# A change to a kernel

A Trainium2 kernel in raw Bass. Each change is traced through the code before it is run; then its result is given, and at the end why.

## The inputs

From the reference program:

~~~python
D_MODEL = 1024
BATCH = 1
SEQ = 256
DEPTH = 2
N_MIXERS = 2
N_A = (DEPTH + 1) // N_MIXERS
N_B = DEPTH // N_MIXERS
S5_WIDTH = D_MODEL
S5_GROUP = 16
S5_GROUPS = S5_WIDTH // S5_GROUP
S5_STATE = 64
S5_CHUNK = 128
S5_DT_MIN = 1e-3
S5_DT_MAX = 1e-1
N_HEADS = 8
HEAD_DIM = D_MODEL // N_HEADS
ATTN_WIDTH = N_HEADS * HEAD_DIM
MOBA_BLOCK = 256
MOBA_TOPK = 3
Q_BLOCK = 128
ROPE_THETA = 500000.0
ROT_DIM = HEAD_DIM // 4
D_FF = 2816
MACARON_WEIGHT = 0.5
EPS = 1e-6
GRID_W = 64
HEAD_DIM_2 = 64
ROPE_THETA_2 = 10000.0
NEG_INF = -1e30
A_HEADS = 8
A_KV_HEADS = 2
B_HEADS = 8
B_BRANCHES = ((128, 1), (512, 4), (2048, 16))
NUM_BUCKETS = 32
REL_MAX_DISTANCE = 1024
C_HEADS = 16
C_Q_RANK = 256
C_KV_RANK = 128
C_NOPE_DIM = 64
C_ROPE_DIM = 32
C_V_DIM = 64
D_FF_2 = 4 * D_MODEL
A_Q_W = A_HEADS * HEAD_DIM_2
A_KV_W = A_KV_HEADS * HEAD_DIM_2
B_W = B_HEADS * HEAD_DIM_2
AB_IN_W = A_Q_W + 2 * A_KV_W + 3 * B_W
AB_OUT_IN = A_Q_W + B_W
C_QK_DIM = C_NOPE_DIM + C_ROPE_DIM
def setup_inputs(seed=0):
    out = dict(first_inputs(seed))
    for name, value in second_inputs(seed + 1).items():
        if name != "x":
            out[name + "_2"] = value
    return out
def setup_inputs(seed=0):
    import zlib
    import numpy as np
    out = dict(_drawn_inputs(seed))
    spreads = {}
    factors = {'ffn_norm': 3.06,
     'mix_norm': 4.856,
     's5_a_re': 8.0,
     'moba_q_norm': 8.0,
     'moba_k_norm': 8.0,
     'norm_mix_g_2': 7.587,
     'norm_mlp_g_2': 2.716,
     'a_q_norm_g_2': 8.0,
     'a_k_norm_g_2': 8.0,
     'rel_bias_2': 3.854,
     'c_q_norm_g_2': 8.0,
     'c_kv_norm_g_2': 8.0,
     'final_norm_g_2': 2.713}
    for name, (base, spread) in spreads.items():
        noise = np.random.default_rng([zlib.crc32(name.encode()), seed]).standard_normal(out[name].shape)
        drawn = base * np.exp(spread * noise) if base else spread * noise
        out[name] = __import__('jax').numpy.asarray(drawn.astype(out[name].dtype))
    for name, factor in factors.items():
        out[name] = (out[name] * factor).astype(out[name].dtype)
    return out
~~~

## The kernel

This version passes the check below. Parts that the changes do not touch are left out, as marked.

~~~python
from contextlib import ExitStack
import numpy as np
import concourse.bass as bass
from concourse import mybir
ALU = mybir.AluOpType
ACT = mybir.ActivationFunctionType
AX = mybir.AxisListType
F32 = mybir.dt.float32
F32R = mybir.dt.float32r
BF16 = mybir.dt.bfloat16
P = 128
T = 256
TT = T // P
D = 1024
KT = D // P
CH = 2048
EPS = 1e-6
NSLOT = 3
FFN_IT = 2816 // (2 * P)
MLP_IT = 4096 // (2 * P)
BODY = 6
NP_S5 = 32
NC = T // 2
NEG = -1e30
PI = 3.1415925
STAGES = [("ffn0", 3 * FFN_IT), ("s5", 12), ("ffn1", 3 * FFN_IT), ("ffn2", 3 * FFN_IT), ("moba", 16),
          ("ffn3", 3 * FFN_IT), ("ab", 13), ("mlp0", 2 * MLP_IT), ("mla", 9), ("mlp1", 2 * MLP_IT)]
FIRST = {}
N_CHUNKS = 0
# ... lines 30 to 32 left out
NORM_OF = {name: k for k, (name, _) in enumerate(STAGES)}
BEFORE = {}
# ... lines 35 to 40 left out
N_NORMS = len(STAGES) + 1
C_GAIN = 0
C_SD = C_GAIN + N_NORMS * KT
C_A = C_SD + KT
C_ID = C_A + 3 * NP_S5
C_RM = C_ID + P
C_RC = C_RM + 2 * TT * 16
C_RA = C_RC + 2 * TT * 16
C_END = C_RA + 2 * TT * 32
G_MQ, G_MK, G_AQ, G_AK, G_CQ, G_CKV, G_END = 0, 128, 256, 320, 384, 640, 768
def build(nc, wstream, xT, params, tgain, s5b, s5c, causal, onehot, logn, relb, out, scratch):
    ctx = ExitStack()
    sems = {}
    def S(name):
        if name not in sems:
            sems[name] = ctx.enter_context(nc.semaphore(name))
        return sems[name]
    at = [16512]
    def sb(name, shape, dt=F32, where=None):
        size = (2 if dt == BF16 else 4) * int(np.prod(shape[1:]))
        off = at[0] if where is None else where
        if where is None:
            at[0] += (size + 31) // 32 * 32
        return nc.alloc_sbuf_tensor_at(name, shape, dt, offset=off)
    with ctx:
# ... lines 66 to 76 left out
        WB = 4 * 2 * NC * 4
# ... lines 78 to 91 left out
        rtok = sb("rtok", [P, TT])
# ... lines 93 to 95 left out
        BT = sb("BT", [P, 32, P])
        CL = sb("CL", [P, 2, 2, NP_S5, 32])
        K0 = sb("K0", [P, KT, P])
        LB = sb("LB", [P, 2, 2, NP_S5, 32])
# ... lines 100 to 114 left out
        tk = [sb(f"tk{b}", [P, TT, 2 * P]) for b in range(2)]
        tsq = [sb(f"tsq{b}", [P, TT, 2 * P]) for b in range(2)]
        tg = sb("tg", [P, G_END])
        tred = [sb(f"tred{b}", [P, TT, 4]) for b in range(2)]
# ... lines 119 to 141 left out
        ps = ctx.enter_context(nc.psum_tensor("ps", [P, 8, 512], F32))
        block = ctx.enter_context(nc.Block())
        ident = par[:, C_ID:C_ID + P]
        def gain(k, j):
            return par[:, C_GAIN + k * KT + j:C_GAIN + k * KT + j + 1]
        def rope(c, n):
            v = par[:, c:c + 2 * TT * n].rearrange("p (a t n) -> p a t n", a=2, t=TT)
            return v[:, 0], v[:, 1]
        def at_iter(base, per, i):
            return base if i is None else i * per + base
# ... lines 152 to 155 left out
        def hid_hi(b):
            return hhi2[:, :, :] if b == 2 else hhi[:, b, :, :]
        def hid_lo(b):
            return hlo2[:, :, :] if b == 2 else hlo[:, b, :, :]
        def bank2(b):
            return ps[:, b, :].rearrange("p (m t) -> p m t", m=2)
        def both(v):
            return v.unsqueeze(1).to_broadcast([P, 2, T])
        def half_bank(b, m):
            return ps[:, b, m * T:(m + 1) * T]
        names = ("dt", "x", "th", "k", "r", "s", "sh", "c", "mag", "lr", "li", "nr", "den", "cr", "ci",
                 "tA", "tB", "mag2", "e2c", "e2s")
        Q = {n: sm[:, i, :] for i, n in enumerate(names)}
        a_re = par[:, C_A:C_A + NP_S5]
        a_im = par[:, C_A + NP_S5:C_A + 2 * NP_S5]
        log_dt = par[:, C_A + 2 * NP_S5:C_A + 3 * NP_S5]
        def row(dst, W=256, norm=None, rope=None, v=None, dup=False, rev=False):
            return dict(dst=dst, W=W, norm=norm, rope=rope, v=v, dup=dup, rev=rev)
        def reversed_tiles(v):
            return v.rearrange("p m (t c) -> p (m t) c", t=TT)[:, :, ::-1]
        RM, RA, RC = (C_RM, 16), (C_RA, 32), (C_RC, 16)
        TOK = {
            "moba": [row(None, v=(0, 256, 256 * q)) for q in range(4)]
            + [row(("q", 2 * q), norm=(2, 128, G_MQ), rope=(0, 2, 128, *RM)) for q in range(4)]
            + [row(("k", 2 * q), norm=(2, 128, G_MK), rope=(0, 2, 128, *RM)) for q in range(4)],
            "ab": [row(("q", 2 * q), norm=(4, 64, G_AQ), rope=(0, 4, 64, *RA)) for q in range(2)]
            + [row(("k", 0), W=128, norm=(2, 64, G_AK), rope=(0, 2, 64, *RA), v=(128, 128, 0), dup=True)]
            + [row(("q", 4 + 2 * q), rev=True) for q in range(2)] + [row(("k", 2 + 2 * q)) for q in range(2)]
            + [row(None, v=(0, 256, 128 + 256 * q)) for q in range(2)],
            "mla": [row(("cq", 0), norm=(1, 256, G_CQ)),
                    row(("ckv", 0), W=160, norm=(1, 128, G_CKV), rope=(128, 1, 32, *RC))],
        }
        for st, rows in TOK.items():
            for q, c in enumerate(rows):
                c["q"] = q
            for kind in ("dst", "norm", "rope"):
                for n, c in enumerate([c for c in rows if c[kind]]):
                    c["n_" + kind] = n
        HEADS = {
            "moba": [dict(q=qT[:, i, :], k=kT[:, i, :], v=128 * i, tile=i, row=0, dv=128, scale=128 ** -0.5,
                          bias="mask") for i in range(8)],
            "ab": [dict(q=qT[64 * (i % 2):64 * (i % 2) + 64, i // 2, :], k=kT[64 * (i % 2):64 * (i % 2) + 64, i // 4, :],
                        v=64 * (i // 4), tile=i // 2, row=64 * (i % 2), dv=64, scale=64 ** -0.5, bias=None)
                   for i in range(8)]
            + [dict(q=qT[64 * (i % 2):64 * (i % 2) + 64, 4 + i // 2, :],
                    k=kT[64 * (i % 2):64 * (i % 2) + 64, 2 + i // 2, :],
                    v=128 + 64 * i, tile=4 + i // 2, row=64 * (i % 2), dv=64, scale=64 ** -0.5, bias=i) for i in range(8)],
            "mla": [dict(q=qT[0:96, i, :], k=kT[0:96, i, :], v=64 * i, tile=i // 2, row=64 * (i % 2), dv=64,
                         scale=96 ** -0.5, bias=None) for i in range(16)],
        }
        for hs in HEADS.values():
            for n, hd in enumerate(hs):
                hd["n_bias"] = sum(x["bias"] is not None for x in hs[:n])
        def rope_steps(eng, chain, x, tmp, cos, sin, half):
            hn = x.shape[2]
            c = cos.unsqueeze(2).to_broadcast([P, TT, hn, half])
            s = sin.unsqueeze(2).to_broadcast([P, TT, hn, half])
            x1, x2 = x[:, :, :, 0:half], x[:, :, :, half:2 * half]
            n = TT * hn * half
            m1 = tmp[:, 0:n].rearrange("p (t h d) -> p t h d", t=TT, h=hn)
            m2 = tmp[:, n:2 * n].rearrange("p (t h d) -> p t h d", t=TT, h=hn)
            chain(eng.tensor_tensor(m1, x1, s, ALU.mult))
            chain(eng.tensor_tensor(m2, x2, s, ALU.mult))
# ... lines 219 to 222 left out
        def tk_ready(st, c):
            if c["rope"]:
                return S(st + "_roped"), c["n_rope"] + 1
            if c["norm"]:
                return S(st + "_normed"), normed_upto(st, c)
            return S(st + "_tk"), 2 * c["n_dst"] + 2
        def evacuated(st, c):
            if c["v"]:
                return S(st + "_evac"), sum(x["v"] is not None for x in TOK[st][:c["q"] + 1])
            return S(st + "_tk"), 2 * c["n_dst"] + 2
        def normed_upto(st, c):
            return sum(TT * x["norm"][0] for x in TOK[st][:c["q"] + 1] if x["norm"])
        def token_major(k):
            return k < len(STAGES) and STAGES[k][0] in TOK
        @block.sync
        def _(sp):
            def load(n, i, slot):
                if i is not None or n >= NSLOT:
                    sp.wait_ge(S("wlo_ready"), at_iter(n - NSLOT + 1, NSLOT, i))
                src = wstream[n] if i is None else wstream[bass.ds(i * NSLOT + n, 1)].rearrange("o p c -> (o p) c")
                sp.dma_start(raw[:, slot, :], src).then_inc(S(f"raw_landed{slot}"), 16)
            sp.dma_start(par[:, :], params).then_inc(S("par_loaded"), 16)
            sp.dma_start(h[:, :, :], xT.rearrange("(k p) t -> p k t", p=P)).then_inc(S("x_loaded"), 16)
# ... lines 246 to 256 left out
        def _(pool):
            n_chain = [0]
            def chain(ins):
                n_chain[0] += 1
                ins.then_inc(S("pool_chain"), 1)
                pool.wait_ge(S("pool_chain"), n_chain[0])
            def norm_scale(k):
                for b in range(4):
                    if k == 0:
                        pool.wait_ge(S("x_loaded"), 16)
                    else:
                        pool.wait_ge(S("h_ready"), 4 * (k - 1) + b + 1)
                    hb = h[:, 2 * b:2 * b + 2, :]
                    chain(pool.tensor_tensor(sq[:, 2 * b:2 * b + 2, :], hb, hb, ALU.mult))
                    if b:
                        chain(pool.tensor_tensor(sq[:, 0:2, :], sq[:, 0:2, :], sq[:, 2 * b:2 * b + 2, :], ALU.add))
                    else:
                        chain(pool.tensor_tensor(sq[:, 0, :], sq[:, 0, :], power[:, 2:3].to_broadcast([P, T]), ALU.add))
                pool.tensor_tensor(sq[:, 0, :], sq[:, 0, :], sq[:, 1, :], ALU.add).then_inc(S("ss_summed"), 1)
                if token_major(k):
                    pool.wait_ge(S("ms_copied"), [n for n in range(k + 1) if token_major(n)].index(k) + 1)
                    pool.tensor_tensor(rtok[:, :], rtok[:, :], power[:, 0:1].to_broadcast([P, TT]), ALU.pow)\
                        .then_inc(S("rtok_ready"), 1)
            def token_rows(st, _):
                for c in TOK[st]:
                    if not c["dst"]:
                        continue
                    b = c["n_dst"] % 2
                    if c["norm"]:
                        hn, w, _g = c["norm"]
                        pool.wait_ge(S(st + "_tk"), 2 * c["n_dst"] + 2)
                        src = tk[b][:, :, 0:hn * w]
                        pool.tensor_tensor(tsq[b][:, :, 0:hn * w], src, src, ALU.mult).then_inc(S(st + "_sq"), 1)
                        pool.wait_ge(S(st + "_red"), c["n_norm"] + 1)
                        ms = tred[b][:, :, 0:hn]
                        chain(pool.tensor_scalar(ms, ms, 1.0 / w, EPS, ALU.mult, ALU.add))
                        pool.tensor_tensor(trr[b][:, :, 0:hn], ms,
                                           power[:, 0:1].unsqueeze(2).to_broadcast([P, TT, hn]), ALU.pow)\
                            .then_inc(S(st + "_root"), 1)
                    if c["rope"]:
                        c0, hn, w, table, half = c["rope"]
                        pool.wait_ge(S(st + "_normed"), normed_upto(st, c))
                        cos, sin = rope(table, half)
                        x = tk[b][:, :, c0:c0 + hn * w].rearrange("p t (h d) -> p t h d", h=hn)
                        rope_steps(pool, chain, x, tsq[b][:, :, :].rearrange("p t c -> p (t c)"), cos, sin, half)
                        if c["dup"]:
                            for t in range(TT):
                                chain(pool.tensor_copy(
                                    tsq[b][:, t, :].rearrange("p (v e d) -> p v e d", v=2, e=2),
                                    tk[b][:, t, 0:128].rearrange("p (v d) -> p v d", v=2).unsqueeze(2)
                                    .to_broadcast([P, 2, 2, 64])))
                        if c["dst"][0] == "ckv":
                            chain(pool.memset(krp[:, :, 0:64], 0.0))
                            chain(pool.tensor_copy(krp[:, :, 64:96], tk[b][:, :, 128:160]))
                        pool.nop().then_inc(S(st + "_roped"), 1)
            def normalise(st):
                for s in range(len(HEADS[st])):
                    b = s % 2
                    pool.wait_ge(S(st + "_exp"), 2 * s + 2)
                    chain(pool.tensor_tensor(rinv[b][:, :], rs[b][:, :], power[:, 1:2].to_broadcast([P, TT]), ALU.pow))
                    pool.tensor_tensor(pm[b][:, :, :], pm[b][:, :, :],
                                       rinv[b][:, :].unsqueeze(2).to_broadcast([P, TT, T]), ALU.mult)\
                        .then_inc(S(st + "_pn"), 1)
# ... lines 320 to 367 left out
            def times_lambda(dst_re, dst_im, re, im, op_re, op_im):
                for dst, x, y, op in ((dst_re, re, im, op_re), (dst_im, im, re, op_im)):
                    chain(pool.tensor_tensor(dst, x, lr, ALU.mult))
                    chain(pool.tensor_tensor(tmp, y, li, ALU.mult))
                    chain(pool.tensor_tensor(dst, dst, tmp, op))
            times_lambda(LB[:, 0, 0], LB[:, 1, 0], LB[:, 0, 1], LB[:, 1, 1], ALU.subtract, ALU.add)
            pool.wait_ge(S("c_loaded"), 64)
# ... lines 375 to 387 left out
                pool.tensor_tensor(p1[:, :, 0, :], p1[:, :, 0, :], p2[:, :, 1, :], ALU.subtract)\
                    .then_inc(S("s5_h"), 1)
                pool.tensor_tensor(p1[:, :, 1, :], p1[:, :, 1, :], p2[:, :, 0, :], ALU.add)\
                    .then_inc(S("s5_h"), 1)
            norm_scale(2)
            norm_scale(3)
            pool.dma_start(tg[:, :], tgain).then_inc(S("tg_loaded"), 16)
            pool.dma_start(mask[:, :, :], causal).then_inc(S("mask_loaded"), 16)
            norm_scale(4)
            token_rows("moba", pool)
            normalise("moba")
            norm_scale(5)
            pool.dma_start(rb[:, :], relb).then_inc(S("rb_loaded"), 16)
            pool.dma_start(oh[:, :], onehot).then_inc(S("rb_loaded"), 16)
            pool.dma_start(lgn[:, :], logn).then_inc(S("rb_loaded"), 16)
            norm_scale(6)
            pool.wait_ge(S("bvec_ready"), 1)
            pool.dma_start(scratch, bvec[:, :]).then_inc(S("bvec_stored"), 16)
            pool.wait_ge(S("bvec_stored"), 16)
            for hd in range(8):
                dst = biasA[:, hd, :] if hd < 5 else biasB[:, hd - 5, :]
                src = bass.AP(scratch.tensor, hd * 512, [[1, P], [1, 384]])
                pool.dma_start(dst, src).then_inc(S("bias_loaded"), 16)
            token_rows("ab", pool)
            normalise("ab")
            norm_scale(7)
            norm_scale(8)
            token_rows("mla", pool)
            normalise("mla")
            norm_scale(9)
            norm_scale(10)
        @block.tensor
        def _(pe):
            def mm(o, l, r, first, last):
                return pe.matmul(o, l, r, start=first, stop=last, skip_group_check=True)
            def mm3(o, lhi, llo, rhi, rlo, first, last):
                mm(o, lhi, rhi, first, False)
                mm(o, lhi, rlo, False, False)
                return mm(o, llo, rhi, False, last)
            def chunk_ready(n, i):
                pe.wait_ge(S("wlo_ready"), at_iter(n + 1, BODY, i))
            def proj(n, i, bank, operand=None, wait_k=None):
                ohi, olo = operand or (xhi, xlo)
                slot = n % NSLOT
                chunk_ready(n, i)
                for m in range(2):
                    for k in range(KT):
                        if m == 0 and wait_k:
                            pe.wait_ge(*wait_k(k))
                        w = slice(m * P, (m + 1) * P)
                        last = mm3(half_bank(bank, m), whi_b[slot][:, k, w], wlo_b[slot][:, k, w],
                                   ohi[:, k, :], olo[:, k, :], k == 0, k == KT - 1)
                last.then_inc(S("w_used"), 1)
            def proj_tok(n, bank, W, wait_k=None):
                slot = n % NSLOT
                chunk_ready(n, None)
                for tt in range(TT):
                    for k in range(KT):
                        if tt == 0 and wait_k:
                            pe.wait_ge(*wait_k(k))
                        t = slice(tt * P, (tt + 1) * P)
                        last = mm3(ps[:, bank, tt * 256:tt * 256 + W], xhi[:, k, t], xlo[:, k, t],
                                   whi_b[slot][:, k, 0:W], wlo_b[slot][:, k, 0:W], k == 0, k == KT - 1)
                last.then_inc(S("w_used"), 1)
            def x_wait(k_norm):
                return lambda k: (S("xlo_ready"), KT * k_norm + k + 1)
            def stats(k, tok=False):
                pe.wait_ge(S("ss_summed"), k + 1)
                if k == 0:
                    pe.wait_ge(S("ones_set"), 2)
                if tok:
                    for tt in range(TT):
                        last = mm(ps[:, 7, tt:tt + 1], sq[:, 0, tt * P:(tt + 1) * P], ones[:, 0:1], True, True)
                else:
                    last = mm(ps[:, 7, 0:T], ones[:, :], sq[:, 0, :], True, True)
                last.then_inc(S("ss_done"), 1)
            def zero_acc():
                for b in range(4):
                    mm(ps[:, b, :], zrow[0:1, 0:P], zrow[0:1, :], True, False)
# ... lines 467 to 479 left out
            def start_stage(k):
                if k == 0:
                    pe.wait_ge(S("ones_set"), 2)
                else:
                    pe.wait_ge(S("h_ready"), 4 * k)
# ... lines 485 to 499 left out
            def mlp(st):
                F, k = FIRST[st], NORM_OF[st]
                proj(F, None, 4, wait_k=x_wait(k))
                start_stage(k)
                zero_acc()
                stats(k)
                with pe.Fori(0, (MLP_IT - 1) // 3) as i:
                    for u in range(3):
                        n = F + 1 + 2 * u
                        pe.wait_ge(S("up_scaled"), at_iter(BEFORE[st]["us"] + 1 + u, 3, i))
                        proj(n, i, 4 + (1 + u) % 3)
                        down(st, n + 1, u, i, u)
                down(st, F + 2 * MLP_IT - 1, MLP_IT - 1, None, (MLP_IT - 1) % 3, final=True)
# ... lines 513 to 580 left out
            def transposes(st, c):
                n = c["n_dst"]
                b, bank = n % 2, 2 + n % 2
                pe.wait_ge(*tk_ready(st, c))
                if n >= 2:
                    pe.wait_ge(S(st + "_rowT"), n - 1)
                src = tsq[b] if c["dup"] else tk[b]
                for m in range(2):
                    for t in range(TT):
                        if c["dst"][0] == "ckv" and m == 1:
                            o, x = ps[0:96, bank, T + t * P:T + (t + 1) * P], krp[:, t, :]
                        else:
                            o, x = ps[:, bank, m * T + t * P:m * T + (t + 1) * P], src[:, t, m * P:(m + 1) * P]
                        last = pe.transpose(o, x, ident)
                last.then_inc(S(st + "_rowt"), 1)
            def project_rows(st):
                F, k = FIRST[st], NORM_OF[st]
                start_stage(k)
                rows = TOK[st]
                waiting = []
                for c in rows:
                    q = c["q"]
                    if q >= 3:
                        pe.wait_ge(*evacuated(st, rows[q - 3]))
                    proj_tok(F + q, 4 + q % 3, c["W"] + (c["v"][1] if c["v"] and c["dst"] else 0),
                             wait_k=x_wait(k) if q == 0 else None)
                    if q == 0:
                        stats(k, tok=True)
                    if len(waiting) == 2:
                        transposes(st, waiting.pop(0))
                    if c["dst"]:
                        waiting.append(c)
                for c in waiting:
                    transposes(st, c)
            def attention(st, o_banks):
                F, hs = FIRST[st], HEADS[st]
                n = len(hs)
                def turn(s):
                    pe.wait_ge(S(st + "_pn"), s + 1)
                    if s >= 2:
                        pe.wait_ge(S(st + "_ptc"), s - 1)
                    for kt in range(TT):
                        for t in range(TT):
                            last = pe.transpose(ps[:, 2 + s % 2, kt * T + t * P:kt * T + (t + 1) * P],
                                                pm[s % 2][:, t, kt * P:(kt + 1) * P], ident)
                    last.then_inc(S(st + "_pt"), 1)
                def pv(s):
                    hd = hs[s]
                    pe.wait_ge(S(st + "_ptc"), s + 1)
                    if hd["tile"] >= 2:
                        pe.wait_ge(S(st + "_olo"), hd["tile"] - 1)
                    o = ps[hd["row"]:hd["row"] + hd["dv"], 4 + hd["tile"] % 2, 0:T]
                    for kt in range(TT):
                        last = pe.matmul(o, vtok[:, kt, hd["v"]:hd["v"] + hd["dv"]], pT[s % 2][:, kt, :],
                                         start=kt == 0, stop=kt == TT - 1, skip_group_check=True)
                    last.then_inc(S(st + "_pv"), 1)
                def scores(s):
                    hd = hs[s]
                    if s >= 2:
                        pe.wait_ge(S(st + "_exp"), 2 * (s - 1))
                    for t in range(TT):
                        last = pe.matmul(ps[:, s % 2, t * T:(t + 1) * T], hd["q"][:, t * P:(t + 1) * P], hd["k"],
                                         start=True, stop=True, skip_group_check=True)
                    last.then_inc(S(st + "_sc"), 1)
# ... lines 645 to 648 left out
                else:
                    pe.wait_ge(S(st + "_rowT"), sum(c["dst"] is not None for c in TOK[st]))
                    pe.wait_ge(S(st + "_evac"), sum(c["v"] is not None for c in TOK[st]))
                for s in range(n + 3):
                    if s < n:
# ... lines 654 to 658 left out
                for q in range(4):
                    proj(F + len(TOK[st]) + (3 if st == "mla" else 0) + q, None, o_banks[q], operand=(yhi, ylo),
                         wait_k=(lambda k: (S(st + "_olo"), k + 1)) if q == 0 else None)
            def dilated_rows():
                pe.wait_ge(S("rb_loaded"), 48)
                pe.matmul(ps[0:8, 6, :], rb[:, :], oh[:, :], start=True, stop=True).then_inc(S("bvec_sum"), 1)
                pe.wait_ge(S("bvec_ready"), 1)
            def mla_up():
                F = FIRST["mla"] + 2
# ... lines 668 to 722 left out
            ffn("ffn3")
            pe.wait_ge(S("h_ready"), 4 * NORM_OF["ab"])
            dilated_rows()
            project_rows("ab")
# ... lines 727 to 735 left out
        def _(act):
            def split_hi(n, i=None):
                slot = n % NSLOT
                act.wait_ge(S(f"raw_landed{slot}"), at_iter(16 * (n // NSLOT + 1), 16 * BODY // NSLOT, i))
                if i is not None or n >= NSLOT:
                    act.wait_ge(S("w_used"), at_iter(n - NSLOT + 1, BODY, i))
                act.copy(whi[:, slot, :], raw[:, slot, :]).then_inc(S("whi_ready"), 1)
            def x_high(k):
                if k == 0:
                    act.wait_ge(S("x_loaded"), 16)
                    act.wait_ge(S("par_loaded"), 16)
                for j in range(KT):
                    if k:
                        act.wait_ge(S("h_ready"), 4 * (k - 1) + j // 2 + 1)
                    act.activation(xhi[:, j, :], h[:, j, :], ACT.Copy, scale=gain(k, j)).then_inc(S("xhi_ready"), 1)
            def out_projection(st, F):
                for q in range(3):
                    split_hi(F + q + 2)
                x_high(NORM_OF[st] + 1)
                split_hi(F + 5)
            def root(k):
                act.wait_ge(S("ss_done"), k + 1)
                if token_major(k):
                    act.copy(rtok[:, :], ps[:, 7, 0:TT]).then_inc(S("ms_copied"), 1)
                else:
                    act.activation(rstd[:, :], ps[:, 7, 0:T], ACT.Sqrt).then_inc(S("root_ready"), 1)
            def silu(st, i0, i):
                act.wait_ge(S("gate_scaled"), at_iter(BEFORE[st]["gs"] + i0 + 1, 2, i))
                act.activation(gs[:, :, :], gs[:, :, :], ACT.Silu).then_inc(S("gate_activated"), 1)
            def hidden(st, i0, i, b, per, n_old):
                act.wait_ge(S("hidden_ready"), at_iter(BEFORE[st]["hid"] + i0 + 1, per, i))
                if n_old is not None:
                    act.wait_ge(S("w_used"), at_iter(n_old + 1, BODY, i))
                act.copy(hid_hi(b), us[:, :, :]).then_inc(S("hidden_hi_ready"), 1)
            def ffn(st):
                F = FIRST[st]
# ... lines 772 to 786 left out
            def mlp(st):
                F = FIRST[st]
                split_hi(F + 2)
                root(NORM_OF[st])
                hidden(st, 0, None, 0, 3, None)
                with act.Fori(0, (MLP_IT - 1) // 3) as i:
                    for u in range(3):
                        c = F + 1 + 2 * u
                        split_hi(c + 2, i)
                        hidden(st, 1 + u, i, (1 + u) % 3, 3, F + 2 * (1 + u) - 4)
                        split_hi(c + 3, i)
                if st != "mlp1":
                    x_high(NORM_OF[st] + 1)
                    split_hi(F + 2 * MLP_IT + 1)
            def s5_angles():
                act.wait_ge(S("par_loaded"), 16)
                act.activation(Q["dt"], log_dt, ACT.Exp).then_inc(S("s5_dt"), 1)
                act.wait_ge(S("s5_x"), 1)
                act.activation(Q["mag"], Q["x"], ACT.Exp).then_inc(S("s5_mag"), 1)
                act.wait_ge(S("s5_red"), 1)
                act.activation(Q["s"], Q["r"], ACT.Sin).then_inc(S("s5_sin"), 1)
                act.activation(Q["sh"], Q["r"], ACT.Sin, scale=0.5).then_inc(S("s5_sin"), 1)
            def s5():
                F, k = FIRST["s5"], NORM_OF["s5"]
# ... lines 811 to 833 left out
                    if q:
                        act.wait_ge(S("s5_us"), q)
                    act.activation(gs[:, :, :], bank2(4 + q), ACT.Sigmoid).then_inc(S("s5_sig"), 1)
                    act.wait_ge(S("s5_us"), q + 1)
                    act.copy(yhi[:, 2 * q:2 * q + 2, :], us[:, :, :]).then_inc(S("s5_yhi"), 1)
                out_projection("s5", F + 8)
            def project_rows(st):
                F, k = FIRST[st], NORM_OF[st]
                waiting = []
                def evacuate(c):
                    q, bank = c["q"], 4 + c["q"] % 3
                    act.wait_ge(S("w_used"), F + q + 1)
                    if q == 0:
                        act.wait_ge(S("rtok_ready"), ("moba", "ab", "mla").index(st) + 1)
                    if c["dst"]:
                        n = c["n_dst"]
                        if n >= 2:
                            act.wait_ge(S(st + "_rowt"), n - 1)
                        for t in range(TT):
                            act.activation(tk[n % 2][:, t, 0:c["W"]], ps[:, bank, t * 256:t * 256 + c["W"]], ACT.Copy,
                                           scale=rtok[:, t:t + 1]).then_inc(S(st + "_tk"), 1)
                    if c["v"]:
                        c0, w, v0 = c["v"]
                        for t in range(TT):
                            last = act.activation(vtok[:, t, v0:v0 + w], ps[:, bank, t * 256 + c0:t * 256 + c0 + w],
                                                  ACT.Copy, scale=rtok[:, t:t + 1])
                        last.then_inc(S(st + "_evac"), 1)
                def turned(c):
                    n = c["n_dst"]
                    bank = 2 + n % 2
                    kind, i0 = c["dst"]
                    act.wait_ge(S(st + "_rowt"), n + 1)
                    if kind in "qk":
                        dst = (qT if kind == "q" else kT)[:, i0:i0 + 2, :]
                        if c["rev"]:
                            act.copy(dst.rearrange("p m (t c) -> p (m t) c", t=TT), reversed_tiles(bank2(bank)))\
                                .then_inc(S(st + "_rowT"), 1)
                        else:
                            act.copy(dst, bank2(bank)).then_inc(S(st + "_rowT"), 1)
                    elif kind == "cq":
                        act.copy(cqhi[:, :, :], bank2(bank)).then_inc(S("mla_cqhi"), 1)
                    else:
                        act.copy(ckhi[:, :], half_bank(bank, 0)).then_inc(S("mla_ckhi"), 1)
                        act.copy(kT[64:96, :, :], half_bank(bank, 1)[64:96].unsqueeze(1).to_broadcast([32, 16, T]))\
                            .then_inc(S("mla_kr"), 1)
                for q, c in enumerate(TOK[st]):
                    split_hi(F + q + 2)
                    if q == 0:
                        root(k)
                    evacuate(c)
                    if len(waiting) == 2:
                        turned(waiting.pop(0))
                    if c["dst"]:
                        waiting.append(c)
                for c in waiting:
                    turned(c)
            def attention(st):
                F, hs = FIRST[st], HEADS[st]
                n = len(hs)
                for s in range(n + 3):
                    if 0 <= s - 2 < n:
                        m = s - 2
                        act.wait_ge(S(st + "_pt"), m + 1)
                        if m >= 2:
                            act.wait_ge(S(st + "_pv"), m - 1)
                        if isinstance(hs[m]["bias"], int):
                            act.copy(pT[m % 2][:, :, :].rearrange("p m (t c) -> p (m t) c", t=TT),
                                     reversed_tiles(bank2(2 + m % 2))).then_inc(S(st + "_ptc"), 1)
                        else:
                            act.copy(pT[m % 2][:, :, :], bank2(2 + m % 2)).then_inc(S(st + "_ptc"), 1)
                    if 0 <= s - 3 < n:
                        m = s - 3
                        hd = hs[m]
                        if hd["row"] + hd["dv"] == P:
                            act.wait_ge(S(st + "_pv"), m + 1)
                            act.copy(yhi[:, hd["tile"], :], ps[:, 4 + hd["tile"] % 2, 0:T]).then_inc(S(st + "_ohi"), 1)
                    if s < n:
                        b, hd = s % 2, hs[s]
                        act.wait_ge(S(st + "_nmx"), s + 1)
                        if s >= 2:
                            act.wait_ge(S(st + "_pt"), s - 1)
                        for t in range(TT):
                            if hd["bias"] is None:
                                src, sc = ps[:, b, t * T:(t + 1) * T], hd["scale"]
                            else:
                                src, sc = lg[b][:, t, :], 1.0
                            act.activation(pm[b][:, t, :], src, ACT.Exp, scale=sc, bias=nmx[b][:, t:t + 1],
                                           accum_out=rs[b][:, t:t + 1]).then_inc(S(st + "_exp"), 1)
                out_projection(st, F + len(TOK[st]) + (3 if st == "mla" else 0))
            def mla_up():
                F = FIRST["mla"] + 2
# ... lines 925 to 964 left out
        def _(dve):
            n_chain = [0]
            def chain(ins):
                n_chain[0] += 1
                ins.then_inc(S("dve_chain"), 1)
                dve.wait_ge(S("dve_chain"), n_chain[0])
            def split_lo(n, i=None):
                slot = n % NSLOT
                dve.wait_ge(S("whi_ready"), at_iter(n + 1, BODY, i))
                dve.tensor_tensor(wlo[:, slot, :], raw[:, slot, :], whi[:, slot, :], ALU.subtract)\
                    .then_inc(S("wlo_ready"), 1)
            def x_low(k, j):
                dve.wait_ge(S("xhi_ready"), KT * k + j + 1)
                dve.scalar_tensor_tensor(out=xlo[:, j, :], in0=h[:, j, :], scalar=gain(k, j), in1=xhi[:, j, :],
                                         op0=ALU.mult, op1=ALU.subtract).then_inc(S("xlo_ready"), 1)
            def advance(k, scale, banks, landed, before, after):
                for b in range(4):
                    if b < 3:
# ... lines 983 to 994 left out
            def inverse_root(k):
                n = sum(not token_major(i) for i in range(k + 1))
                dve.wait_ge(S("root_ready"), n)
                dve.reciprocal(rstd[:, :], rstd[:, :]).then_inc(S("rstd_ready"), 1)
                dve.wait_ge(S("rstd_ready"), n)
            def gate(st, i0, i, b, n_gate):
                dve.wait_ge(S("w_used"), at_iter(n_gate + 1, BODY, i))
                if i0 > 0:
                    dve.wait_ge(S("hidden_ready"), at_iter(BEFORE[st]["hid"] + i0, 2, i))
                dve.tensor_tensor(gs[:, :, :], bank2(4 + 2 * b), both(rstd[:, :]), ALU.mult)\
                    .then_inc(S("gate_scaled"), 1)
# ... lines 1006 to 1021 left out
            def acc_landed(st, n):
                return lambda b: (S("acc_done"), BEFORE[st]["acc"] + b + 1) if b < 3 else (S("w_used"), n)
# ... lines 1024 to 1041 left out
            def mlp(st):
                F, k = FIRST[st], NORM_OF[st]
                split_lo(F + 2)
                inverse_root(k)
                dve.nop().then_inc(S("up_scaled"), 1)
                hidden(st, 0, None, 0, 3, F)
                with dve.Fori(0, (MLP_IT - 1) // 3) as i:
                    for u in range(3):
                        c = F + 1 + 2 * u
                        split_lo(c + 2, i)
                        hidden(st, 1 + u, i, (1 + u) % 3, 3, c)
                        split_lo(c + 3, i)
                n = F + 2 * MLP_IT
                advance(k + 1, 1.0, range(4), acc_landed(st, n), lambda b: None, lambda: split_lo(n + 1))
            def out_projection(st, F, banks):
                advance(NORM_OF[st] + 1, 1.0, banks, lambda b: (S("w_used"), F + b + 1),
                        before=lambda b: split_lo(F + b + 2), after=lambda: split_lo(F + 5))
            def s5_coefficients():
                TT_, TS = dve.tensor_tensor, dve.tensor_scalar
# ... lines 1061 to 1094 left out
            def s5():
# ... lines 1096 to 1103 left out
                def turn_back(j):
                    b = j % 2
                    dve.wait_ge(S("s5_v"), j + 1)
                    if j >= 2:
                        dve.wait_ge(S("s5_scan"), 8 * (j - 1))
                        dve.wait_ge(S("s5_a"), 2 * (j - 1))
                    v = ps[:, 4:8, 0:2 * NC].rearrange("p r (i c) -> p r i c", i=2)
                    for dst, e in ((t1[b], Ec), (t2[b], Es)):
                        eb = e[:, 4 * j:4 * j + 4, :].unsqueeze(2).to_broadcast([P, 4, 2, NC])
                        last = dve.tensor_tensor(dst[:, :, :, :], v, eb, ALU.mult)
                    last.then_inc(S("s5_t"), 1)
                def skip(j):
                    dve.wait_ge(S("s5_y"), j + 1)
                    dve.scalar_tensor_tensor(out=sq[:, j, :], in0=sq[:, j, :], scalar=par[:, C_SD + j:C_SD + j + 1],
                                             in1=half_bank(j % 4, 0), op0=ALU.mult, op1=ALU.add)\
                        .then_inc(S("s5_yd"), 1)
                turn_back(0)
                for j in range(KT):
# ... lines 1122 to 1133 left out
                    if j:
                        dve.wait_ge(S("s5_y"), j)
                    for dst, e in ((p1, Ec), (p2, Es)):
                        eb = e[:, 4 * j:4 * j + 4, :].unsqueeze(2).to_broadcast([P, 4, 2, NC])
                        last = dve.tensor_tensor(dst[:, :, :, :], gst[:, :, :, :], eb, ALU.mult)
                    last.then_inc(S("s5_p"), 1)
                    if j:
# ... lines 1141 to 1149 left out
                    split_lo(F + 4 + q + 2)
                    dve.wait_ge(S("s5_sig"), q + 1)
                    if q:
                        dve.wait_ge(S("s5_ylo"), q)
                    dve.tensor_tensor(us[:, :, :], sq[:, t, :], gs[:, :, :], ALU.mult).then_inc(S("s5_us"), 1)
                    dve.wait_ge(S("s5_yhi"), q + 1)
                    dve.tensor_tensor(ylo[:, t, :], us[:, :, :], yhi[:, t, :], ALU.subtract).then_inc(S("s5_ylo"), 1)
                out_projection("s5", F + 8, range(4))
            def project_rows(st):
                F, k = FIRST[st], NORM_OF[st]
                for q, c in enumerate(TOK[st]):
                    split_lo(F + q + 2)
                    if not c["norm"]:
                        continue
                    hn, w, g = c["norm"]
                    b = c["n_dst"] % 2
                    if c["n_norm"] == 0 and st == "moba":
                        dve.wait_ge(S("tg_loaded"), 16)
                    dve.wait_ge(S(st + "_sq"), c["n_norm"] + 1)
                    dve.reduce_sum(tred[b][:, :, 0:hn],
                                   tsq[b][:, :, 0:hn * w].rearrange("p t (h d) -> p t h d", h=hn), AX.X)\
                        .then_inc(S(st + "_red"), 1)
                    dve.wait_ge(S(st + "_root"), c["n_norm"] + 1)
                    for t in range(TT):
                        for hd in range(hn):
                            x = tk[b][:, t, hd * w:(hd + 1) * w]
                            dve.scalar_tensor_tensor(out=x, in0=x, scalar=trr[b][:, t, hd:hd + 1], in1=tg[:, g:g + w],
                                                     op0=ALU.mult, op1=ALU.mult).then_inc(S(st + "_normed"), 1)
            def attention(st, o_banks):
                F, hs = FIRST[st], HEADS[st]
                n = len(hs)
                for s in range(n + 3):
                    if s < n:
                        b, hd = s % 2, hs[s]
                        dve.wait_ge(S(st + "_sc"), s + 1)
                        if s >= 2:
                            dve.wait_ge(S(st + "_exp"), 2 * (s - 1))
                        src = bank2(b)
                        if hd["bias"] is not None:
                            if hd["n_bias"] == 0:
                                dve.wait_ge(S("mask_loaded" if st == "moba" else "bias_loaded"),
                                            16 if st == "moba" else 128)
                            for t in range(TT):
                                i = hd["bias"]
                                if i == "mask":
                                    add = mask[:, t, :]
# ... lines 1196 to 1198 left out
                                dve.scalar_tensor_tensor(out=lg[b][:, t, :], in0=ps[:, b, t * T:(t + 1) * T],
                                                         scalar=hd["scale"], in1=add, op0=ALU.mult, op1=ALU.add)\
                                    .then_inc(S(st + "_lg"), 1)
                            dve.wait_ge(S(st + "_lg"), 2 * hd["n_bias"] + 2)
                            src = lg[b][:, :, :]
                        chain(dve.reduce_max(mx[b][:, :], src, AX.X))
                        dve.tensor_scalar(nmx[b][:, :], mx[b][:, :], -hd["scale"] if hd["bias"] is None else -1.0,
                                          None, ALU.mult).then_inc(S(st + "_nmx"), 1)
                    if 0 <= s - 3 < n and hs[s - 3]["row"] + hs[s - 3]["dv"] == P:
                        tile = hs[s - 3]["tile"]
                        dve.wait_ge(S(st + "_ohi"), tile + 1)
                        dve.tensor_tensor(ylo[:, tile, :], ps[:, 4 + tile % 2, 0:T], yhi[:, tile, :], ALU.subtract)\
                            .then_inc(S(st + "_olo"), 1)
                out_projection(st, F + len(TOK[st]) + (3 if st == "mla" else 0), o_banks)
            def mla_up():
                F = FIRST["mla"] + 2
# ... lines 1215 to 1218 left out
                dve.tensor_tensor(cklo[:, :], half_bank(3, 0), ckhi[:, :], ALU.subtract).then_inc(S("mla_cklo"), 1)
                cos, sin = rope(C_RC, 16)
                for g in range(2):
                    split_lo(F + g + 2)
# ... lines 1223 to 1259 left out
            for j in range(KT):
                dve.scalar_tensor_tensor(out=h[:, j, :], in0=h[:, j, :], scalar=gain(10, j), in1=rstd[:, :],
                                         op0=ALU.mult, op1=ALU.mult).then_inc(S("out_ready"), 1)
def by_feature(w, cols):
    k, n = w.shape
    return w.reshape(k // P, P, n // cols, cols).transpose(2, 1, 0, 3).reshape(n // cols, P, -1)
def by_rows(w):
    f, d = w.shape
    return w.reshape(f // (2 * P), 2, P, d).transpose(0, 2, 1, 3).reshape(f // (2 * P), P, 2 * d)
def widened(c):
    out = np.zeros(c.shape[:2] + (CH,), np.float32)
    out[:, :, :c.shape[2]] = c
    return out
def interleaved(ups, down):
    out = []
    for i in range(len(down) + 1):
        if i < len(down):
            out += [u[i] for u in ups]
        if i > 0:
            out.append(down[i - 1])
    return np.stack(out)
def rope_table(pos, theta, dim):
    inv = theta ** (-np.arange(0, dim, 2, dtype=np.float32) / np.float32(dim))
    return pos.astype(np.float32)[:, None] * inv.astype(np.float32)[None, :]
def token_table(ang):
    both_ = np.stack([np.cos(ang), np.sin(ang)]).astype(np.float32)
    return both_.reshape(2, TT, P, -1).transpose(2, 0, 1, 3).reshape(P, -1)
def buckets():
    d = np.arange(-(T - 1), T)
    n = np.abs(d)
    nf = np.maximum(n, 1).astype(np.float32)
    large = 8 + (np.log(nf / 8) / np.float32(np.log(1024 / 8)) * 8).astype(np.int32)
    b = np.where(d > 0, 16, 0) + np.where(n < 8, n, np.minimum(large, 15))
    count = (n <= 64).astype(int) + ((n % 4 == 0) & (n <= 256)) + ((n % 16 == 0) & (n <= 1024))
    return b, count
def kernel(**inputs):
    import concourse.bacc as bacc
    from concourse.bass_utils import run_bass_kernel_spmd
    a = {k: np.asarray(v) for k, v in inputs.items()}
    def swiglu(l, s):
        return interleaved([by_feature(a["ffn_w_gate"][l, s], 256), by_feature(a["ffn_w_up"][l, s], 256)],
                           by_rows(a["ffn_w_down"][l, s]))
    def mlp(l):
        return interleaved([by_feature(a["mlp_w1_2"][l], 256)], by_rows(a["mlp_w2_2"][l]))
    qkv = by_feature(a["moba_w_qkv"][0], 256)
    down = np.zeros((D, 512), np.float32)
    down[:, :416] = a["c_w_down_2"][0]
    ukv = a["c_w_ukv_2"][0].reshape(P, 16, 2, 64).transpose(0, 2, 1, 3).reshape(1, P, CH)
    wstream = np.concatenate([
        swiglu(0, 0),
        by_feature(a["s5_w_in"][0], 256), by_feature(a["s5_w_glu"][0], 256), by_feature(a["s5_w_out"][0], 256),
        swiglu(0, 1), swiglu(1, 0),
        qkv[8:12], qkv[0:8], by_feature(a["moba_w_out"][0], 256),
        swiglu(1, 1),
        by_feature(a["ab_w_in_2"][0], 256), by_feature(a["ab_w_out_2"][0], 256),
        mlp(0),
        by_feature(down, 256), widened(by_feature(a["c_w_uq_2"][0], 768)), ukv, by_feature(a["c_w_out_2"][0], 256),
        mlp(1)])
    assert wstream.shape == (N_CHUNKS, P, CH), wstream.shape
    f, m = a["ffn_norm"], a["mix_norm"]
    gains = np.stack([f[0, 0], m[0], f[0, 1], f[1, 0], m[1], f[1, 1], a["norm_mix_g_2"][0], a["norm_mlp_g_2"][0],
                      a["norm_mix_g_2"][1], a["norm_mlp_g_2"][1], a["final_norm_g_2"]])
    gains = gains.reshape(N_NORMS, KT, P).transpose(2, 0, 1).reshape(P, -1)
    def states(x):
        return x.reshape(NP_S5, 2, 64).transpose(1, 2, 0).reshape(P, NP_S5)
    pos = np.arange(T)
    ax = np.concatenate([rope_table(pos // 64, 10000.0, 32), rope_table(pos % 64, 10000.0, 32)], -1)
    params = np.concatenate([
        gains, a["s5_d"][0].reshape(KT, P).T, states(a["s5_a_re"][0]), states(a["s5_a_im"][0]),
        states(np.repeat(a["s5_log_dt"][0], 64).reshape(64, 64)), np.eye(P, dtype=np.float32),
        token_table(rope_table(pos, 500000.0, 32)), token_table(rope_table(pos, 10000.0, 32)), token_table(ax)], axis=1)
# ... lines 1331 to 1347 left out
    args = [nc.dram_tensor("in_" + n, v.shape, F32, kind="ExternalInput").ap() for n, v in arrays.items()]
    out = nc.dram_tensor("out_hT", (D, T), F32, kind="ExternalOutput").ap()
    scratch = nc.dram_tensor("bias_rows", (8, 512), F32, kind="Internal").ap()
# ... lines 1351 to 1354 left out
~~~

## The check

Each version is built for the chip and then run in the instruction-level simulator with its race detector on. The run must end, and the outputs must be finite and agree with the reference within bounds. A version can fail by a data race, a semaphore race, a deadlock, NaN or inf, wrong values, a read of memory that it has not written, or a refusal by the build. The simulator fills memory that was never written with NaN and refuses most reads of bytes that still belong to an earlier tile.

## Change 1, to the kernel above

~~~diff
--- before.py
+++ after.py
@@ -175,9 +175,9 @@
             return v.rearrange("p m (t c) -> p (m t) c", t=TT)[:, :, ::-1]
         RM, RA, RC = (C_RM, 16), (C_RA, 32), (C_RC, 16)
         TOK = {
-            "moba": [row(None, v=(0, 256, 256 * q)) for q in range(4)]
-            + [row(("q", 2 * q), norm=(2, 128, G_MQ), rope=(0, 2, 128, *RM)) for q in range(4)]
-            + [row(("k", 2 * q), norm=(2, 128, G_MK), rope=(0, 2, 128, *RM)) for q in range(4)],
+            "moba": [row(("q", 2 * q), norm=(2, 128, G_MQ), rope=(0, 2, 128, *RM)) for q in range(4)]
+            + [row(("k", 2 * q), norm=(2, 128, G_MK), rope=(0, 2, 128, *RM)) for q in range(4)]
+            + [row(None, v=(0, 256, 256 * q)) for q in range(4)],
             "ab": [row(("q", 2 * q), norm=(4, 64, G_AQ), rope=(0, 4, 64, *RA)) for q in range(2)]
             + [row(("k", 0), W=128, norm=(2, 64, G_AK), rope=(0, 2, 64, *RA), v=(128, 128, 0), dup=True)]
             + [row(("q", 4 + 2 * q), rev=True) for q in range(2)] + [row(("k", 2 + 2 * q)) for q in range(2)]
@@ -284,10 +284,7 @@
                     b = c["n_dst"] % 2
                     if c["norm"]:
                         hn, w, _g = c["norm"]
-                        pool.wait_ge(S(st + "_tk"), 2 * c["n_dst"] + 2)
-                        src = tk[b][:, :, 0:hn * w]
-                        pool.tensor_tensor(tsq[b][:, :, 0:hn * w], src, src, ALU.mult).then_inc(S(st + "_sq"), 1)
-                        pool.wait_ge(S(st + "_red"), c["n_norm"] + 1)
+                        pool.wait_ge(S(st + "_sq"), c["n_norm"] + 1)
                         ms = tred[b][:, :, 0:hn]
                         chain(pool.tensor_scalar(ms, ms, 1.0 / w, EPS, ALU.mult, ALU.add))
                         pool.tensor_tensor(trr[b][:, :, 0:hn], ms,
@@ -403,12 +400,12 @@
             norm_scale(6)
             pool.wait_ge(S("bvec_ready"), 1)
             pool.dma_start(scratch, bvec[:, :]).then_inc(S("bvec_stored"), 16)
+            token_rows("ab", pool)
             pool.wait_ge(S("bvec_stored"), 16)
             for hd in range(8):
                 dst = biasA[:, hd, :] if hd < 5 else biasB[:, hd - 5, :]
                 src = bass.AP(scratch.tensor, hd * 512, [[1, P], [1, 384]])
                 pool.dma_start(dst, src).then_inc(S("bias_loaded"), 16)
-            token_rows("ab", pool)
             normalise("ab")
             norm_scale(7)
             norm_scale(8)
@@ -606,7 +603,7 @@
                              wait_k=x_wait(k) if q == 0 else None)
                     if q == 0:
                         stats(k, tok=True)
-                    if len(waiting) == 2:
+                    if len(waiting) == 2 or (waiting and not c["dst"]):
                         transposes(st, waiting.pop(0))
                     if c["dst"]:
                         waiting.append(c)
@@ -849,6 +846,15 @@
                         n = c["n_dst"]
                         if n >= 2:
                             act.wait_ge(S(st + "_rowt"), n - 1)
+                        if c["norm"]:
+                            hn, w, _g = c["norm"]
+                            for t in range(TT):
+                                for hd in range(hn):
+                                    last = act.activation(
+                                        tsq[n % 2][:, t, hd * w:(hd + 1) * w],
+                                        ps[:, bank, t * 256 + hd * w:t * 256 + (hd + 1) * w], ACT.Square,
+                                        scale=rtok[:, t:t + 1], accum_out=tred[n % 2][:, t, hd:hd + 1])
+                            last.then_inc(S(st + "_sq"), 1)
                         for t in range(TT):
                             act.activation(tk[n % 2][:, t, 0:c["W"]], ps[:, bank, t * 256:t * 256 + c["W"]], ACT.Copy,
                                            scale=rtok[:, t:t + 1]).then_inc(S(st + "_tk"), 1)
@@ -881,7 +887,7 @@
                     if q == 0:
                         root(k)
                     evacuate(c)
-                    if len(waiting) == 2:
+                    if len(waiting) == 2 or (waiting and not c["dst"]):
                         turned(waiting.pop(0))
                     if c["dst"]:
                         waiting.append(c)
@@ -1165,10 +1171,6 @@
                     b = c["n_dst"] % 2
                     if c["n_norm"] == 0 and st == "moba":
                         dve.wait_ge(S("tg_loaded"), 16)
-                    dve.wait_ge(S(st + "_sq"), c["n_norm"] + 1)
-                    dve.reduce_sum(tred[b][:, :, 0:hn],
-                                   tsq[b][:, :, 0:hn * w].rearrange("p t (h d) -> p t h d", h=hn), AX.X)\
-                        .then_inc(S(st + "_red"), 1)
                     dve.wait_ge(S(st + "_root"), c["n_norm"] + 1)
                     for t in range(TT):
                         for hd in range(hn):
@@ -1301,7 +1303,6 @@
                            by_rows(a["ffn_w_down"][l, s]))
     def mlp(l):
         return interleaved([by_feature(a["mlp_w1_2"][l], 256)], by_rows(a["mlp_w2_2"][l]))
-    qkv = by_feature(a["moba_w_qkv"][0], 256)
     down = np.zeros((D, 512), np.float32)
     down[:, :416] = a["c_w_down_2"][0]
     ukv = a["c_w_ukv_2"][0].reshape(P, 16, 2, 64).transpose(0, 2, 1, 3).reshape(1, P, CH)
@@ -1309,7 +1310,7 @@
         swiglu(0, 0),
         by_feature(a["s5_w_in"][0], 256), by_feature(a["s5_w_glu"][0], 256), by_feature(a["s5_w_out"][0], 256),
         swiglu(0, 1), swiglu(1, 0),
-        qkv[8:12], qkv[0:8], by_feature(a["moba_w_out"][0], 256),
+        by_feature(a["moba_w_qkv"][0], 256), by_feature(a["moba_w_out"][0], 256),
         swiglu(1, 1),
         by_feature(a["ab_w_in_2"][0], 256), by_feature(a["ab_w_out_2"][0], 256),
         mlp(0),
~~~

### Trace

1. The diff, hunk by hunk.
   - `TOK["moba"]`: q rows become q=0..3, k rows 4..7, v rows 8..11.
   - Pool `token_rows`: drops `pool.wait_ge(S(st + "_tk"), ...)`, the squaring into `tsq[b]` and the wait on `_red`. It now waits on `_sq`.
   - Pool, ab: `token_rows("ab", pool)` moves ahead of the `bvec_stored` wait and the eight bias DMAs.
   - PE and ACT `project_rows`: rows without `dst` also pop one waiting row.
   - ACT `evacuate`: new `ACT.Square` instructions read PSUM bank 4 + q % 3, write `tsq[n % 2]`, accumulate into `tred[n % 2]`, and increment `_sq` once before the copies into `tk`.
   - DVE `project_rows`: drops the wait on `_sq`, the `reduce_sum` and the `_red` increment.
   - Host: `qkv` is removed; the moba chunks go in natural order.

2. Weight order. `by_feature(a["moba_w_qkv"][0], 256)` has 12 chunks, and the old code took 8:12 as v and 0:8 as q, k. The new rows read q at 0..3, k at 4..7 and v at 8..11, with `v=(0, 256, 256 * q)` still from q = 0..3. The count stays 12 + 4 = 16, as in `("moba", 16)`. This closes.

3. Popping of waiting rows, moba. At q=2 rows 0 and 1 wait, so row 0 is popped and row 2 appended. At q=7 row 5 is popped, leaving 6 and 7. At q=8 the length is 2, so row 6 goes; nothing is appended. At q=9 `waiting and not c["dst"]` pops row 7. At q=10 and 11 the list is empty. PE and ACT use the same condition, so `_rowt` and `_rowT` are produced in the same row order. In ab, rows 7 and 8 have no `dst`; n=5 and n=6 are popped there. All mla rows have `dst`.

4. Could the new order deadlock? PE at q waits `evacuated(st, rows[q - 3])`: at q=3 that is `_tk` >= 2 from row 0; at q=11 row 8, `_evac` >= 1. ACT evacuating row 2 waits `_rowt` >= 1, which PE gives by transposing row 0 after projecting row 2. That transpose needs `_roped` >= 1, which needs `_normed` from DVE, `_root` from Pool and `_sq` from ACT row 0, all issued earlier. At q=8 PE transposes n=6, waiting `_rowT` >= 5, from ACT `turned` of n=4, made at q=6. No cycle appears in the printed waits.

5. The moved bias DMAs. The waiter is DVE: `dve.wait_ge(... "bias_loaded" ..., 128)` at the first biased head, s=8 in ab. Pool issues the eight DMAs after `token_rows` and before `normalise("ab")`, so they precede any need for Pool inside attention, and 8 × 16 = 128. `token_rows` does not need the biases. The store-then-read order through `scratch` keeps its wait of 16. The allocations of `biasA` and `biasB` are left out, so aliasing cannot be judged. On the printed waits this closes.

6. Is the Square legal? It reads PSUM and writes SBUF on ScalarE, with a `[P, 1]` scale and an accumulator output; the Trainium skill lists Square and the accumulator among what ACTIVATE offers. For a moba row, hn=2 and w=128, so four instructions cover columns 0..127 and 128..255 for t=0,1. `rtok` is ready: at q=0 ACT waits `rtok_ready` before this block. Each `tred` slot [t, hd] holds a sum over w elements, which Pool then multiplies by 1/w. The arithmetic agrees with the old reduce.

7. Are `tsq` and `tred` free when ACT writes them? For n=0 and 1 nothing in the stage used them. For n=2, ACT waits `_rowt` >= 1, so row 0 has been transposed. PE did that after `tk_ready`, which is `_roped` >= 1 in moba; Pool incremented that after its chained rope steps through `tsq[0]`, and after the in-place update and power over `tred[0]`. For ab n=2 the same wait covers row 0, and for the `dup` row itself the Square is complete before Pool overwrites `tsq[0]`, through `_sq`. Is one increment on the last Square enough for the four? ScalarE is a strict FIFO according to the Trainium skill's PSUM page, and the last instruction carries the increment, so the earlier ones are taken as done. This closes.

8. Now `tk`. The removed Pool wait on `_tk` also ordered DVE: formerly `_tk` → Pool squares → `_sq` → DVE. Which wait replaces it? Row 0 of moba, n=0, b=0. ACT issues four Squares, the fourth with `last.then_inc(S(st + "_sq"), 1)`, so `_sq` becomes 1. Only then does it issue two copies:
   `act.activation(tk[n % 2][:, t, 0:c["W"]], ...)` with `.then_inc(S(st + "_tk"), 1)`, for t=0 and t=1.
   Pool passes `pool.wait_ge(S(st + "_sq"), c["n_norm"] + 1)` at 1, does the small `tensor_scalar` and `pow` over [P, 2, 2], and increments `_root`. DVE passes `dve.wait_ge(S(st + "_root"), 1)` and runs `dve.scalar_tensor_tensor(out=x, in0=x, ...)` with x = `tk[0][:, 0, 0:128]` and so on, in place.

9. Does any other DVE wait cover those copies? `split_lo(F + q + 2)` waits `whi_ready` for chunk F+2 at q=0. On ACT, `split_hi(F + q + 2)` comes before `evacuate(c)`, so that increment precedes the copies and says nothing of them. `tg_loaded` comes from a Pool DMA. `_root` depends on `_sq` only. The next ACT split, of F+3, would follow the copies, but DVE waits for it only at q=1, after row 0's normalising. Nothing DVE waits on follows `_tk`.

10. Do later users repair it? `tk_ready` for a moba row returns `_roped`; for the mla cq row it returns `_normed`. Pool's rope waits `_normed`. Both descend from DVE, not from `_tk`. PE does wait `_tk` >= 2 for row 0 at q=3, too late for DVE at row 0. So the ACT write and the DVE read and write of `tk[0]` have no order, in row 0 and again in every normed row of moba, ab and mla. In timing, two 256-element copies run beside two tiny Pool instructions and semaphore hops, so the copies may often finish first; the missing edge is there regardless.

11. PSUM. The Square and Copy read the same bank in one engine's queue. PE reuses bank 4 at q=3 after `_tk` >= 2 of row 0, which follows both, so the new reads are released properly. Stats use bank 7, transposes banks 2 and 3. No bank conflict is added.

12. Weighing. Weight order, row popping, the bias DMAs and the `tsq`/`tred` reuse hold on the printed lines. The fault is the early `_sq`: Pool and DVE no longer wait for ACT's copies into `tk`. The first instance is moba row 0, and the edge is missing on every schedule, though wrong data is only possible. The forecast is a data race on `tk[0]` between ScalarE's copy and VectorE's in-place scaling; stale or unwritten bytes would be its later effect.

Verdict before the run: it fails with a data race (chance of passing: 4 in 100).

### Result

The version failed with a data race.

~~~text
RaceCondition: Single-core race (core 0)
READ(tk0_90) without proper synchronization with prior op WRITE(tk0_90) which is Activation instruction #262, but this READ is only synchronized with Activation instructions through #261.
Prior Instruction I-7855 : ACT Activation out=[dt.float32@tk0_90_set:[[512, 128], [1, 256]]] in=[dt.float32@ps_set+2048:[[4096, 128], [1, 256]], 0, dt.float32@rtok_74_set:[[2, 128], [1, 1]], 0] func=ActivationFunctionType.Copy  update:S[moba_tk]++1
Current Instruction I-9476 : DVE TensorScalarPtr wait:S[moba_root]>=1 out=[dt.float32@tk0_90_set:[[512, 128], [1, 128]]] in=[dt.float32@tk0_90_set:[[512, 128], [1, 128]], dt.float32@trr0_97_set:[[8, 128], [1, 1]], dt.float32@tg_94_set:[[768, 128], [1, 128]]] op0=AluOpType.mult reverse0=False op1=AluOpType.mult reverse1=False apply_transpose=False is_tensor_scalar_addr=False is_scalar_tensor_tensor=True is_tensor_tensor_scan=False negate_second_output=False  update:S[moba_normed]++1
~~~

## Trying a fix

Steps 8 to 10 found this. DVE instruction I-9476, released by `moba_root` >= 1, touches `tk0_90`, which ACT copy #262 (I-7855, `moba_tk`) writes; its waits reach only #261, evidently the fourth Square. DVE gets its own `_tk` wait.

~~~diff
--- before.py
+++ after.py
@@ -1172,4 +1172,5 @@
                     if c["n_norm"] == 0 and st == "moba":
                         dve.wait_ge(S("tg_loaded"), 16)
+                    dve.wait_ge(S(st + "_tk"), 2 * c["n_dst"] + 2)
                     dve.wait_ge(S(st + "_root"), c["n_norm"] + 1)
                     for t in range(TT):
~~~

Each row with `dst` increments `_tk` twice, so 2 * n_dst + 2 covers both copies of the row in moba, ab and mla. Pool's rope and PE's transposes inherit the order through `_normed`. ACT's copies of row n need nothing from DVE's row n, so no cycle arises. The remaining risk is a hidden second fault: left-out aliases of `tsq`, `bvec` or the bias tiles in ab, where the DMA wait moved. Chance of passing: 86 in 100.

The patched version passed the check.

The pass confirms that the added `_tk` wait orders the scaling after both copies, and the check found no second fault behind it; the patched version was not run on a chip. Whether `tsq`, `bvec` or the bias tiles share memory with other tensors stands in left-out lines, so on that point only the pass speaks. The patch cures the fault and keeps the whole change. It gives up only the unsafe overlap of DVE's scaling with the copies; Pool's work on `tred` may still overlap them. The moved bias DMAs and the new row order passed only together with it, so no run tested either alone.

## Why change 1 failed

The deciding rule comes from the code and the message, and the skill's overview says the same: engines run in parallel and synchronize only through semaphores, so a wait covers only what is ordered before the increments it counts. `_sq` on the last Square says nothing of copies issued after it. Before the change, Pool's wait on `_tk`, followed by `_sq` and `_red`, protected these lines. A chip could scale stale `tk` or have the copy overwrite the scaled row; no run shows whether its timing lets this happen.

The trace in hindsight. The forecast was right. Steps 8 and 9 decided it, and both hold. Step 7 takes the earlier Squares as done on queue order; the patched version keeps that single increment and passes, so the simulator accepts it, which settles nothing about the chip. The pass also agrees with step 4 (no deadlock), step 2 (weight order) and step 5, whose aliasing doubt rested on left-out allocations. The trace named no second fault, and none showed.

To carry over. When a semaphore increment moves to another engine or ahead of other writes, list every buffer that its waiters use downstream. Check that each write to it by another engine is still ordered against that use: a write whose data the use needs must come before an increment that the waiters wait for, directly or through other engines.
